# A change to a kernel

A Trainium2 kernel in Tile. Each change is traced through the code before it is run; then its result is given, and at the end why.

## The inputs

From the reference program:

~~~python
D_MODEL = 1024
BATCH = 1
SEQ = 256
DEPTH = 1
CHUNK = 64
Q_BLOCK = 128
EPS = 1e-6
FOX_HEADS = 4
FOX_DIM = 128
GDN_HEADS = 4
GDN_DK = 128
GDN_DV = 128
GDN_CONV = 4
SB_HEADS = 4
SB_DIM = 128
MEM_TOKENS = 256
MEM_HEADS = 4
MEM_DIM = 128
D_FF = 2816
FFN_CONV = 3
N_BRANCH = 3
FOX_W = FOX_HEADS * FOX_DIM
GDN_KW = GDN_HEADS * GDN_DK
GDN_VW = GDN_HEADS * GDN_DV
SB_W = SB_HEADS * SB_DIM
MEM_W = MEM_HEADS * MEM_DIM
IN_SPLITS = (
    FOX_W, FOX_W, FOX_W, FOX_HEADS,
    GDN_KW, GDN_KW, GDN_VW, GDN_HEADS, GDN_HEADS, GDN_VW,
    SB_W, SB_W, SB_W,
    N_BRANCH * D_MODEL,
)
N_IN = sum(IN_SPLITS)
D_MIX = D_MODEL
N_ATTN_HEADS = 8
ATTN_HEAD_DIM = 64
D_ATTN = N_ATTN_HEADS * ATTN_HEAD_DIM
D_POOL = D_MIX - D_ATTN
POOL_WINDOWS = (2, 4, 8, 16)
N_POOL_GROUPS = len(POOL_WINDOWS)
POOL_GROUP_DIM = D_POOL // N_POOL_GROUPS
D_IN = 3 * D_ATTN + D_POOL
MOBA_BLOCK = 256
MOBA_TOPK = 3
Q_CHUNK = 32
N_MEM = 256
XA_HEADS = 4
XA_HEAD_DIM = D_MODEL // XA_HEADS
def setup_inputs(seed=0):
    out = dict(first_inputs(seed))
    for name, value in second_inputs(seed + 1).items():
        if name != "x":
            out[name + "_2"] = value
    return out
def setup_inputs(seed=0):
    import zlib
    import numpy as np
    out = dict(_drawn_inputs(seed))
    spreads = {}
    factors = {'norm_mix': 3.277,
     'fox_qnorm': 8.0,
     'fox_knorm': 8.0,
     'gdn_onorm': 6.936,
     'gate_bias': 8.0,
     'norm_xq': 8.0,
     'norm_mem': 8.0,
     'mq_norm': 8.0,
     'mk_norm': 8.0,
     'norm_ffn': 12.602,
     'ffn_conv_b': 24.774,
     'ffn1_pre_g_2': 64.0,
     'ffn1_post_g_2': 64.0,
     'mix_pre_g_2': 48.081,
     'pool_scale_2': 56.432,
     'mix_post_g_2': 54.945,
     'xa_pre_g_2': 8.0,
     'mem_g_2': 6.633,
     'xa_post_g_2': 63.22,
     'ffn2_pre_g_2': 64.0,
     'ffn2_post_g_2': 64.0}
    for name, (base, spread) in spreads.items():
        noise = np.random.default_rng([zlib.crc32(name.encode()), seed]).standard_normal(out[name].shape)
        drawn = base * np.exp(spread * noise) if base else spread * noise
        out[name] = __import__('jax').numpy.asarray(drawn.astype(out[name].dtype))
    for name, factor in factors.items():
        out[name] = (out[name] * factor).astype(out[name].dtype)
    return out
~~~

## The kernel

This version passes the check below. Parts that the changes do not touch are left out, as marked.

~~~python
import numpy as np
import concourse.bass as bass
import concourse.tile as tile
from concourse import mybir
F32 = mybir.dt.float32
F32R = mybir.dt.float32r
AF = mybir.ActivationFunctionType
ALU = mybir.AluOpType
AX = mybir.AxisListType
PSUM = bass.MemoryType.PSUM
P = 128
T = 256
D = 1024
DFF = 2816
NFF = DFF // P
NEG = -1.0e30
PRINT = True
EST = {}
SPLIT_AHEAD = 4
RAWS = 3
PMM = 3
SPLIT_SURE = 3
LAZY = 0.2
HEADS = 2
LIMIT = {"s2": 6, "pat": 5}
SLACK = 0.15
LN_EXP = "natural_log_exp_and_others"
def columns(entries):
    out, n = {}, 0
    for name, w in entries:
        out[name] = (n, w)
        n += w
    return out, n
VEC, NVEC = columns((
    ("eps1", 1), ("eps128", 1), ("eps4", 1), ("sgn", 1), ("rowbias", 1), ("alog", 1), ("norm_mix", 8),
    ("ones", P),
    ("norm_xq", 8), ("norm_mem", 8), ("norm_ffn", 8),
    ("ffn1_pre_g_2", 8), ("ffn1_post_g_2", 8), ("mix_pre_g_2", 8), ("mix_post_g_2", 8),
    ("xa_pre_g_2", 8), ("mem_g_2", 8), ("xa_post_g_2", 8), ("ffn2_pre_g_2", 8),
    ("ffn2_post_g_2", 8),
    ("gate_bias", 24), ("ffn_conv", 3 * 2 * NFF), ("ffn_conv_b", 2 * NFF), ("gdn_conv", 48),
    ("fox_qnorm", 1), ("fox_knorm", 1), ("mq_norm", 1), ("mk_norm", 1), ("gdn_onorm", 1),
    ("pool_scale_2", 4),
))
NVEC0 = VEC["ones"][0]
CON, NCON = columns((
    ("ident", P), ("rst", T), ("m1l", P), ("u1", P), ("uinc", P),
    ("y2", 64), ("y4", 64), ("y8", 64), ("y16", 64), ("y32", 64),
    ("negtri", P), ("negones", P), ("sb01", P), ("sbneg", 384),
    ("foxm", 384), ("alibi", 384), ("cnt", 4 * 16),
))
def const_tables():
    c = np.zeros((P, NCON), np.float32)
    def put(name, a):
        o, w = CON[name]
        c[:, o:o + w] = np.asarray(a, np.float32).reshape(P, w)
    i = np.arange(P)
    r, q = i[:, None], i[None, :]
    put("ident", r == q)
    rst = np.zeros((P, T))
    rst[0:4] = 1
    rst[64:68] = (np.arange(T) % 64 != 0)[None]
    put("rst", rst)
    put("m1l", (r // 2 == q // 2) & (r == q + 1))
    put("u1", (r // 2 == q // 2) & (q == r + 1))
    for s in (2, 4, 8, 16, 32):
        even = i[(i // s) % 2 == 0][None, :]
# ... lines 68 to 78 left out
    t = np.arange(16)
    put("cnt", np.broadcast_to(np.stack([1.0 / np.minimum(t + 1, w) for w in (2, 4, 8, 16)])
                               .astype(np.float32)[None], (P, 4, 16)))
    return c
class Pace:
    HOP = 0.13
    def __init__(self, nc):
# ... lines 86 to 97 left out
        self.vector = Queue(self, nc.vector, "dve")
        self.gpsimd = Queue(self, nc.gpsimd, "pool")
        self.sync = Queue(self, nc.sync, "dma")
    @staticmethod
    def cells(ap):
        row = ap.ap[0][0]
        lo = ap.offset % row if row else 0
        hi = lo + sum(s * (n - 1) for s, n in list(ap.ap)[1:])
        return ap.tensor.name, lo // 64, hi // 64
    def ready(self, *aps):
        t = 0.0
        for ap in aps:
            n, a, b = self.cells(ap)
            d = self.due.get(n, {})
            t = max([t] + [d.get(i, 0.0) for i in range(a, b + 1)])
        return t
    def issue(self, eng, op, args, kwargs):
        aps = [a for a in list(args) + list(kwargs.values()) if hasattr(a, "tensor")]
        if eng == "dma":
            out = args[0]
            n = 1
# ... lines 119 to 123 left out
        else:
            size = lambda a: int(np.prod([w for _, w in list(a.ap)[1:]]))
            n = max(size(a) for a in aps) if aps else 0
            cols = sum(1 for a in aps[1:] if size(a) == 1 and n > 1)
            start = max(self.free[eng], self.ready(*aps[1:]) + self.HOP if len(aps) > 1 else 0.0)
            if eng == "pe":
                n = size(args[0])
                rate = 1.2 if op == "transpose" else 2.4 if args[1].dtype == F32R else 0.6
                cost = n / rate + 2
                if op == "matmul":
                    cost = max(cost, size(args[1]) / (1.2 if rate > 1 else 0.6) + 1)
                start = max(self.free[eng], self.ready(*(args[1:3] if op == "matmul" else args[1:2])) + self.HOP)
            elif op == "preload_act_table_set":
                cost = 1283
            elif eng == "act":
                cost = 95 + n / 1.2 + 90 * cols
            elif eng == "dve":
                cost = 70 + n / 0.96 + 60 * cols
            else:
                cost = 46 if op == "memset" and n < 64 else 150 + n * 2.1
            if aps:
                start = max(start, self.base.get(args[0].tensor.name, 0.0))
            if eng == "pe":
                cost *= self.clock(start)
            end = start + cost / 1e3
            self.free[eng] = end
            if eng == "pe":
                end += 0.1
        outs = [args[0]] if args and hasattr(args[0], "tensor") else []
# ... lines 153 to 165 left out
    def clock(self, t):
        self.idles = [(a, b) for a, b in self.idles if b > t - 4.0]
        if t - self.free["pe"] > 0.05:
            self.idles.append((self.free["pe"], t))
        idle = sum(b - max(a, t - 4.0) for a, b in self.idles)
        if idle > 2.1:
            self.cold = 2
        elif idle < 0.4:
            self.cold = 1
        return self.cold
    def begin(self, tile, t):
        self.base[tile.tensor.name] = t
        return tile
    def tile(self, key, bufs, t):
        ring = self.rings.setdefault(key, [])
        if len(ring) >= bufs and key[1] in ("wh", "wl", "raw", "pmm", "sq", "rb", "s1", "row"):
            self.base[t.tensor.name] = self.used.get(ring[-bufs], 0.0) + self.HOP
        ring.append(t.tensor.name)
        return t
class Tiles:
    def __init__(self, pace, pool, bufs):
        self.pace, self.pool, self.bufs = pace, pool, bufs
    def tile(self, shape, dt, tag=None, bufs=None, name=None):
        kw = {k: v for k, v in (("tag", tag), ("bufs", bufs)) if v is not None}
        return self.pace.tile((id(self), tag or name), bufs or self.bufs, self.pool.tile(shape, dt, name=name, **kw))
class Queue:
    def __init__(self, pace, engine, name):
        self.pace, self.engine, self.eng = pace, engine, name
    def __getattr__(self, op):
        fn = getattr(self.engine, op)
        def call(*args, **kwargs):
            self.pace.issue(self.eng, op, args, kwargs)
            r = fn(*args, **kwargs)
            if PRINT:
                EST[r.ins.name] = self.pace.span
            return r
        return call
class Job:
    def __init__(self, loads, ncols, act, done, kind="a", need=None, full=None, ready=None, rev=False, late_lo=False):
        self.loads = loads
        self.ncols = ncols
# ... lines 207 to 209 left out
        self.need = need
        self.full = full
        self.ready = ready
        self.ps = None
# ... lines 214 to 217 left out
        k0 = 0
        for name, c, nk in loads:
            for ka in range(0, nk, kper):
                kb = min(nk, ka + kper)
                self.pieces.append({"src": (name, c, ka * ncols, kb * ncols), "k": (k0 + ka, k0 + kb)})
            k0 += nk
        if rev:
            self.pieces.reverse()
class Thread:
    def __init__(self, gen):
        self.gen, self.due = gen, 0.0
class Stream:
    def __init__(self, K):
        self.K = K
        self.pace = K.nc
        self.threads = []
        self.pending = []
        self.ld = self.sp = self.ahead = 0
        self.pcs = []
    def spawn(self, gen):
        th = Thread(gen)
        self.threads.append(th)
        self.advance(th)
        return th
    def advance(self, th):
        self.pace.last = 0.0
        try:
            t = next(th.gen)
        except StopIteration:
            self.threads.remove(th)
            return
        th.due = self.pace.last if t is None else t
    def join(self, *gens):
        ths = [self.spawn(g) for g in gens]
        while any(t in self.threads for t in ths):
            yield
    def step(self):
        self.pace.now = max(self.pace.now, self.pace.free["pe"])
        for th in list(self.threads):
            if th in self.threads and th.due <= self.pace.now + SLACK:
                self.advance(th)
        self.flush()
        if self.sp < self.ahead and max(self.pace.free["act"], self.pace.free["dve"]) <= self.pace.now + LAZY:
            self.split_to(self.sp + 1)
    def flush(self):
        while self.pending:
            j = self.pending[0]
            if j.ready is not None and not (j.ready.v is not None and self.pace.ready(j.ready.v) <= self.pace.now + SLACK):
                break
            self.pending.pop(0)
            j.done(j.ps)
# ... lines 269 to 283 left out
    def set_jobs(self, jobs):
        self.pcs = []
        for g in jobs:
            g = g if isinstance(g, list) else [g]
            for i in range(max(len(j.pieces) for j in g)):
                self.pcs += [(j, j.pieces[i]) for j in g if i < len(j.pieces)]
    def split_to(self, n):
        while self.sp < min(n, len(self.pcs)):
            self.load_to(self.sp + 1)
            self.K.split_weight(self.pcs[self.sp][1])
            self.sp += 1
            if self.ahead:
                self.load_to(self.sp + RAWS)
    def load_to(self, n):
        while self.ld < min(n, len(self.pcs)):
            self.K.load_weight(self.pcs[self.ld][1])
            self.ld += 1
    def run(self):
        begun = []
        for i, (job, pc) in enumerate(self.pcs):
            self.ahead = min(i + SPLIT_AHEAD, len(self.pcs))
            self.split_to(i + SPLIT_SURE)
            for cond, at in ((job.need, job.pieces[0]), (job.full, job.pieces[-1])):
                if cond is not None and pc is at:
                    self.idle(cond)
# ... lines 309 to 323 left out
class Kern:
    def __init__(self, tc, pools, aps):
        self.tc = tc
        self.nc = Pace(tc.nc)
        self.p = {n: Tiles(self.nc, pool, bufs) for n, (pool, bufs) in pools.items()}
        self.w = aps
        self.n = 0
        self.live = {k: [0.0] * m for k, m in LIMIT.items()}
    def nm(self, s):
        self.n += 1
        return f"{s}_{self.n}"
    def V(self, name, j=0):
        o, _ = VEC[name]
        return self.vec[:, o + j:o + j + 1]
    def ones(self):
        o, w = VEC["ones"]
        return self.vec[:, o:o + w]
    def C(self, name):
        o, w = CON[name]
        return self.con[:, o:o + w]
    def a4(self, dt=F32, tag="a4"):
        bufs = {"a4": 12, "g": 12, "sg": 2}[tag]
        return self.p["a"].tile([P, 4, T], dt, tag=tag, bufs=bufs, name=self.nm(tag))
    def g4(self):
        return self.a4(F32, "g")
    def room(self, **n):
        for k, m in n.items():
            while True:
                t = sorted(self.live[k])
                if len(t) >= m and t[m - 1] <= self.nc.now + SLACK:
                    break
                yield t[m - 1] if len(t) >= m else None
    def drop(self, **n):
        for k, m in n.items():
            self.live[k] += [self.nc.last + self.nc.HOP] * m
    def take(self, k):
        t = min(self.live[k])
        self.live[k].remove(t)
        return t
    def s2(self):
        t = self.take("s2")
        return self.nc.begin(self.p["s2"].tile([P, 2, T], F32, tag="s2", name=self.nm("s2")), t)
    def s1(self, tag="s1"):
        w = 16 + T if tag == "row" else T
        return self.p["s1"].tile([P, w], F32, tag=tag, name=self.nm(tag))
    def tiny(self, w):
        return self.p["tiny"].tile([P, w], F32, tag=f"tiny{w}", name=self.nm("tiny"))
    def pmm(self):
        return self.p["pmm"].tile([P, 2, T], F32, tag="pmm", name=self.nm("pmm"))
    def pat(self):
        t = self.take("pat")
        return self.nc.begin(self.p["pat"].tile([P, 512], F32, tag="pat", name=self.nm("pat")), t)
    def mm(self, out, lhsT, rhs, start, stop):
        return self.nc.tensor.matmul(out, lhsT, rhs, start=start, stop=stop, skip_group_check=True)
    def tt(self, out, a, b, op, eng=None):
        (eng or self.nc.vector).tensor_tensor(out, a, b, op=op)
    def table(self, name):
        self.nc.scalar.preload_act_table_set(name)
    def load_weight(self, pc):
        name, c, a, b = pc["src"]
        raw = self.p["raw"].tile([P, 1024], F32, tag="raw", name=self.nm("raw"))
        pc["raw"] = raw[:, :b - a]
        self.nc.sync.dma_start(pc["raw"], self.w[name][c][:, a:b])
    def split_weight(self, pc):
        _, _, a, b = pc["src"]
        m = b - a
        hi = self.p["wh"].tile([P, 1024], F32R, tag="wh", name=self.nm("wh"))[:, :m]
        lo = self.p["wl"].tile([P, 1024], F32R, tag="wl", name=self.nm("wl"))[:, :m]
        self.nc.scalar.activation(hi, pc["raw"], AF.Copy)
        self.nc.vector.tensor_tensor(lo, pc["raw"], hi.bitcast(F32), op=ALU.subtract)
        pc["hl"] = hi, lo
    def products(self, job, pc):
        nt = job.ncols // P if job.kind == "a" else 2
        if job.ps is None:
            job.ps = [self.pmm() for _ in range((nt + 1) // 2)]
        act = job.act()
        hi, lo = pc["hl"]
        ka, kb = pc["k"]
        first, last = pc is job.pieces[0], pc is job.pieces[-1]
        for i in ((0, 1, 2) if job.late_lo else (0, 2, 1)):
            for n in range(nt):
                out = job.ps[n // 2][:, n % 2, :]
                for k in range(ka, kb):
                    xh, xl = act(k)
                    if job.kind == "a":
                        s = (k - ka) * job.ncols + n * P
                        a, b = (lo if i == 1 else hi)[:, s:s + P], (xl if i == 2 else xh)
# ... lines 411 to 417 left out
    def new_act(self, nk, tag="a4"):
        n4 = (nk + 3) // 4
        his = [self.a4(F32R, tag) for _ in range(n4)]
        los = [self.a4(F32R, tag) for _ in range(n4)]
        def act(k):
            return his[k // 4][:, k % 4, :], los[k // 4][:, k % 4, :]
        return act
    def split_hi(self, act, k, src, g=None):
        if g is None:
            self.nc.scalar.activation(act(k)[0], src, AF.Copy)
        else:
            self.nc.scalar.activation(act(k)[0], src, AF.Copy, scale=g)
    def split_lo(self, act, k, src, g=None, eng=None):
        hi, lo = act(k)
        if g is None:
            self.tt(lo, src, hi.bitcast(F32), ALU.subtract, eng)
        else:
            self.nc.vector.scalar_tensor_tensor(lo, src, g, hi.bitcast(F32), op0=ALU.mult, op1=ALU.subtract)
    def split(self, act, k, src, g=None, lo_eng=None):
        self.split_hi(act, k, src, g)
        self.split_lo(act, k, src, g, lo_eng)
    def sq_begin(self):
        return {"acc": None, "left": 4, "adds": 2}
    def sq_add(self, st, src):
        q = self.p["sq"].tile([P, 2, T], F32, tag="sq", name=self.nm("sq"))
# ... lines 443 to 450 left out
        yield
        self.nc.gpsimd.tensor_tensor(st["acc"], st["acc"], q, op=ALU.add)
        st["adds"] -= 1
    def sq_rows(self, st, box, eps="eps1", scale=1.0 / D, urgent=False, col=False):
# ... lines 455 to 459 left out
        else:
            yield nc.ready(st["last"])
            nc.gpsimd.tensor_tensor(st["acc"], st["acc"], st["last"], op=ALU.add)
            one = self.s1()
            nc.gpsimd.tensor_tensor(one, st["acc"][:, 0, :], st["acc"][:, 1, :], op=ALU.add)
            parts = [one]
            yield
        yield from self.room(pat=1)
        ps = self.pat()
# ... lines 469 to 480 left out
        rb = self.p["rb"].tile([P, T + 2], F32, tag="rb", name=self.nm("rb"))
# ... lines 482 to 485 left out
    def headnorm(self, src, dst, g, scale, eps, a=0, b=4):
        nc = self.nc
        js = [slice(i, i + 2) for i in range(a, b, 2)]
        yield from self.room(s2=len(js))
# ... lines 490 to 508 left out
        yield
    def rb2(self, rb, n=2):
        return rb[:, None, 0:T].to_broadcast([P, n, T])
    def softmax_pv(self, src, kind, causal, scale, vs, outs):
# ... lines 513 to 524 left out
        yield from self.room(s2=1)
# ... lines 526 to 536 left out
        yield from self.room(pat=1)
# ... lines 538 to 544 left out
        yield from self.room(s2=1)
# ... lines 546 to 553 left out
        yield from self.room(pat=1)
# ... lines 555 to 562 left out
    def split_c(self, act, k, src):
        self.split_hi(act, k, src)
        yield
        self.split_lo(act, k, src)
        self.drop(pat=1)
def fox_head(K, h, q, k, v, crow, y):
    nc = K.nc
    yield from K.room(pat=1)
    ps = K.pat()
# ... lines 572 to 576 left out
    yield from K.room(s2=1)
    t = K.s2().rearrange("p a b -> p (a b)")[:, :384]
    nc.vector.scalar_tensor_tensor(t, ps[:, :384], P ** -0.5, K.C("foxm"), op0=ALU.mult, op1=ALU.add)
    K.drop(pat=1)
    po = []
    def outs():
        po.append(K.pat())
        return [(po[0][:, :T], 0)]
# ... lines 585 to 589 left out
    yield from K.room(pat=1)
    ps = K.pat()
# ... lines 592 to 595 left out
    yield from K.room(s2=2)
# ... lines 597 to 607 left out
    K.drop(s2=2)
    yield
    yield from K.room(s2=1)
    a = flat(K.s2())
    K.tt(a, z, K.C("sbneg"), ALU.add)
    K.drop(pat=1)
# ... lines 614 to 616 left out
    yield from K.room(pat=1)
# ... lines 618 to 620 left out
    K.drop(s2=1)
    yield
    yield from K.split_c(y, h, po[:, :T])
def mem_head(K, h, q, k, v, y):
    yield from K.room(pat=1)
    ps = K.pat()
    for qb in range(2):
        K.mm(ps[:, qb * T:qb * T + T], q[:, h, qb * P:qb * P + P], k[:, h, :], True, True)
    po = []
    def outs():
        po.append(K.pat())
        return [(po[0][:, :T], 0)]
    yield from K.softmax_pv(ps, "pat", False, P ** -0.5, lambda kb, j: v[:, kb, h * P:h * P + P], outs)
    yield from K.split_c(y, h, po[0][:, :T])
# ... lines 635 to 638 left out
    yield from K.room(pat=1)
    ps = K.pat()
# ... lines 641 to 643 left out
    yield from K.room(s2=1)
    t = K.s2().rearrange("p a b -> p (a b)")[:, :384]
    nc.vector.scalar_tensor_tensor(t, K.C("alibi"), 2.0 ** -(hh + 1), ps[:, :384], op0=ALU.mult, op1=ALU.add)
    K.drop(pat=1)
    def outs():
        if not po:
            po.append(K.pat())
        return [(po[0][hs, :T], 0)]
# ... lines 652 to 654 left out
    yield from K.room(pat=1)
    ps = K.pat()
# ... lines 657 to 661 left out
    def outs():
        po.append(K.pat())
        return [(po[0][:, j * T:j * T + T], j) for j in range(2)]
# ... lines 665 to 670 left out
    K.drop(pat=1)
class Gdn:
    def __init__(self, K):
        self.K = K
        self.gated = False
    def rows(self, ps, rb):
        K, nc = self.K, self.K.nc
        R = slice(0, 68)
# ... lines 679 to 693 left out
        self.cf = K.p["c"].tile([4, T], F32, name="cf")
        nc.vector.tensor_scalar(self.cf, c[0:4], -float(P) ** 0.5, None, op0=ALU.mult)
        tl = K.s1("row")[:, :T]
        G = slice(64, 68)
# ... lines 698 to 703 left out
    def v8(a):
        return a.rearrange("p h (t m) -> p (h t) m", t=2)
    def gates(self):
        K, nc = self.K, self.K.nc
        c, tl, v8 = self.c, self.tl, self.v8
        ident = K.C("ident")
        yield from K.room(pat=1)
# ... lines 711 to 716 left out
        cols = K.p["tiny"].tile([P, 4, 4, 2], F32, tag="cols", bufs=1, name=K.nm("cols"))
        pcv = pc.rearrange("p (a t m) -> p a m t", a=2, t=2)
        lb, gc, be, tail = (cols[:, i] for i in range(4))
# ... lines 720 to 722 left out
        K.drop(pat=1)
        nc.vector.tensor_tensor(be, lb, gc, op=ALU.add)
        yield
        ecol = K.p["tiny"].tile([P, 4, 4, 2], F32, tag="ecol", bufs=1, name=K.nm("ecol"))
# ... lines 727 to 729 left out
        yield from K.room(pat=1)
# ... lines 731 to 736 left out
        self.egl = K.p["tiny"].tile([P, 4, 4], F32, tag="egl", bufs=1, name=K.nm("egl"))
        nc.scalar.activation(self.egl, pg[:, :16].rearrange("p (h n) -> p h n", h=4), AF.Exp)
        K.drop(pat=1)
# ... lines 740 to 774 left out
    def conv(self, ypad, j, tap0, dst):
        K, nc = self.K, self.K.nc
        w = lambda h, i: K.V("gdn_conv", tap0 + h * 4 + i)
        for h in (2 * j, 2 * j + 1):
            nc.scalar.activation(dst[:, h, :], ypad[:, h, 4:260], AF.Copy, scale=w(h, 3))
        yield
        for i in (2, 1, 0):
            for h in (2 * j, 2 * j + 1):
                o = dst[:, h, :]
                nc.vector.scalar_tensor_tensor(o, ypad[:, h, 1 + i:257 + i], w(h, i), o, op0=ALU.mult, op1=ALU.add)
        yield
    def main(self, q, k, v):
        K, nc, v8 = self.K, self.K.nc, self.v8
# ... lines 788 to 834 left out
        for s in (2, 4, 8, 16, 32):
            halves = lambda a: a.rearrange("p i (b two s) -> p i b two s", two=2, s=s)
            flat = lambda a: a.rearrange("p i b s -> p (i b) s")
            Y = K.g4()
# ... lines 839 to 870 left out
        U, WT = K.g4(), K.g4()
# ... lines 872 to 884 left out
        O = K.g4()
        vn = K.g4().rearrange("p h (t m) -> p h t m", t=2)
        U4 = U.rearrange("p h (t m) -> p h t m", t=2)
        S = None
        for n in range(4):
# ... lines 890 to 922 left out
            if n < 3:
# ... lines 924 to 932 left out
                S = Sn
# ... lines 934 to 938 left out
        K.drop(s2=1)
# ... lines 940 to 943 left out
    def __init__(self):
        self.v = None
    def ready(self):
        return self.v is not None
def model(K, aps):
    nc = K.nc
    p = K.p
    st = K.st = Stream(K)
    jobs = []
    x = p["x"].tile([P, 8, T], F32, tag="x", name="x")
    done = set()
    has = lambda *names: (lambda: all(n in done for n in names))
    def job(loads, ncols, act, cb, **kw):
        jobs.append(Job(loads, ncols, act, cb, **kw))
    def weave(n):
        jobs[-n:] = [jobs[-n:]]
    def wait(*names):
        while not all(n in done for n in names):
            yield
    def group(name, n, cb):
        left = [n]
        def f(ps, j):
            cb(ps, j)
            done.add(f"{name}.{j}")
            left[0] -= 1
            if left[0] == 0:
                done.add(name)
        return f
    def mark(gen, name):
        yield from gen
        done.add(name)
    def fm(w, c0, n, act, rb, dst, name, scale=None, **kw):
        def put(ps, j):
            if scale is None:
                K.tt(dst(2 * j), ps[0], K.rb2(rb.v), ALU.mult)
            else:
                for i in range(2):
                    nc.vector.scalar_tensor_tensor(dst(2 * j)[:, i, :], ps[0][:, i, :], scale, rb.v[:, 0:T],
                                                   op0=ALU.mult, op1=ALU.mult)
        g = group(name, n, put)
        def one(j):
            job([(w, c0 + j, 8)], 256, lambda: act.v, lambda ps: g(ps, j), ready=rb, **kw)
        return one
    def tm(w, c0, n, act, rb, dst, name, **kw):
        def put(ps, j):
            for t in range(2):
                nc.scalar.activation(dst(j)[:, t, :], ps[0][:, t, :], AF.Copy, scale=rb.v[:, T + t:T + t + 1])
        g = group(name, n, put)
        def one(j):
            job([(w, c0 + j, 8)], 256, lambda: act.v, lambda ps: g(ps, j), kind="b", ready=rb, **kw)
        return one
    class Lazy:
        def __init__(self, make):
            self.make, self.t = make, None
        def __call__(self):
            if self.t is None:
                self.t = self.make()
            return self.t
    def pair_of(*lz):
        return lambda n: lz[n // 4]()[:, n % 4:n % 4 + 2, :]
    def tm_of(lz):
        return lambda j: lz().rearrange("p (t a) b -> p t (a b)", t=2)[:, :, 256 * j:256 * j + 256]
    def residual(loads_of, n, act, gain, need=None, full=None, col=False):
        nact, rb, sq = Box(), Box(), K.sq_begin()
        box = Box()
        left = [n]
        def part(q, m):
# ... lines 1011 to 1023 left out
            yield from K.sq_add(sq, xs)
        def cb(ps, j):
            if j == 0:
                K.table(LN_EXP)
                st.spawn(K.sq_rows(sq, rb, col=col))
            st.spawn(part(ps[0], 2 * j))
        for j in range(n):
            job(loads_of(j), 256, lambda: act.v, lambda ps, j=j: cb(ps, j), need=need, full=full)
        return nact, rb
    def post(loads_of, act, post_g, half, next_gain, need=None, full=None, col=False, rev=False, weave_n=0):
        nact, rb, sq = Box(), Box(), K.sq_begin()
        f = [Lazy(lambda: K.a4(tag="sg")) for _ in range(2)]
        fs = lambda n: f[n // 2]()[:, 2 * (n % 2):2 * (n % 2) + 2, :]
        xs = lambda n: x[:, 2 * n:2 * n + 2, :]
        left = [4]
        def chain():
            r, sq2 = Box(), K.sq_begin()
            yield from K.sq_rows(sq, r, "eps4" if half else "eps1", (4.0 if half else 1.0) / D, urgent=True)
            a = K.new_act(8) if next_gain else None
            if next_gain:
                st.spawn(K.sq_rows(sq2, rb, col=col))
            yield nc.ready(r.v)
            for n in (2, 3):
                K.tt(fs(n), fs(n), K.rb2(r.v), ALU.mult, nc.gpsimd)
            K.tt(fs(0), fs(0), K.rb2(r.v), ALU.mult)
            def finish(n):
                for i in range(2):
                    K.split_hi(a, 2 * n + i, x[:, 2 * n + i, :], K.V(next_gain, 2 * n + i))
                yield
                for i in range(2):
                    K.split_lo(a, 2 * n + i, x[:, 2 * n + i, :], K.V(next_gain, 2 * n + i))
                left[0] -= 1
                if left[0] == 0:
                    nact.v = a
                yield from K.sq_add(sq2, xs(n))
            left[0] = 4
            for n in range(4):
                K.tt(xs(n), xs(n), fs(n), ALU.add)
                if n == 0:
                    K.tt(fs(1), fs(1), K.rb2(r.v), ALU.mult)
                yield nc.ready(xs(n))
                if next_gain:
                    st.spawn(finish(n))
                else:
                    nc.sync.dma_start(aps["out"][:, 2 * n:2 * n + 2, :], xs(n))
        def part(q, n):
            for i in range(2):
                m = 2 * n + i
                nc.scalar.activation(f[m // 4]()[:, m % 4, :], q[:, i, :], AF.Copy, scale=K.V(post_g, m))
            yield from K.sq_add(sq, q)
        def cb(ps, n):
            if n == 0:
                K.table(LN_EXP)
            if left[0] == 1:
                st.spawn(K.sq_add(sq, ps[0]))
                for i in range(2):
                    m = 2 * n + i
                    nc.scalar.activation(f[m // 4]()[:, m % 4, :], ps[0][:, i, :], AF.Copy, scale=K.V(post_g, m))
                st.spawn(chain())
            else:
                st.spawn(part(ps[0], n))
            left[0] -= 1
        for n in range(4):
            job(loads_of(n), 256, lambda: act.v, lambda ps, n=n: cb(ps, n), need=need, full=full, rev=rev)
            if n + 1 == weave_n:
                weave(weave_n)
        return nact, rb
    def down_loads(w):
        return lambda n: [(w, 3 * n + i, nk) for i, nk in enumerate((8, 8, 6))]
# ... lines 1093 to 1099 left out
    def start_part(js):
        for j in js:
            for i in range(2):
                K.split(x0, 2 * j + i, x[:, 2 * j + i, :], K.V("norm_mix", 2 * j + i))
    G = Gdn(K)
# ... lines 1105 to 1107 left out
        def th():
            yield
            yield from G.conv(K.ypad, j, 16 * i, (gq, gk, gv)[i]())
            if i == 2 and j == 1:
                K.table("silu_and_others")
                for lz in (gk, gq, gv):
                    for b in range(2):
                        nc.scalar.activation(lz()[:, 2 * b:2 * b + 2, :], lz()[:, 2 * b:2 * b + 2, :], AF.Silu)
                K.table(LN_EXP)
                done.add("silu")
                st.spawn(mark(G.main(gq(), gk(), gv()), "gdn"))
        st.spawn(th())
    def small_in(ps):
        def th():
            yield from G.rows(ps[0], xrb.v)
            yield from G.gates()
        st.spawn(th())
    sq_, sk_, sv_ = (Lazy(K.a4) for _ in range(3))
    yc, ya, yb = Box(), Box(), Box()
    def make(box, n, tag="a4"):
        if box.v is None:
            box.v = K.new_act(n, tag)
        return box.v
    def tok(lz):
        return lz().rearrange("p (t a) b -> p t (a b)", t=2)
    job([("w_small", 0, 8)], 128, lambda: xact.v, small_in, ready=xrb)
    jq = fm("w_in", 8, 2, xact, xrb, pair_of(sq_), "sq", scale=P ** -0.5)
    jk = fm("w_in", 10, 2, xact, xrb, pair_of(sk_), "sk")
    jv = tm("w_in", 12, 2, xact, xrb, tm_of(sv_), "sv")
    def jg(i, j):
        job([("w_in", 2 * i + j, 8)], 256, lambda: xact.v, lambda ps: gdn_in(ps, i, j), ready=xrb)
# ... lines 1139 to 1150 left out
    def stick_pair(j):
        yield from wait(f"sv.{j}", "silu")
        y = make(yc, 4)
        for h in (2 * j, 2 * j + 1):
            yield from turn(stick_head(K, h, sq_(), sk_(), tok(sv_), y))
            done.add(f"stick{h}")
    heads = [0]
    def turn(gen):
        while heads[0] >= HEADS:
            yield
        heads[0] += 1
        yield from gen
        heads[0] -= 1
    sgb = {}
    def gates(b):
        sg = [Lazy(lambda: K.a4(tag="sg")) for _ in range(2)]
        sgb[b] = sg
        left = [4]
        dst = pair_of(*sg)
        def cb(ps, j):
            K.tt(dst(2 * j), ps[0], K.rb2(xrb.v), ALU.mult)
            left[0] -= 1
            if left[0] == 0:
                done.add(f"raw{b}")
        for j in range(4):
            job([("w_in", 20 + 4 * b + j, 8)], 256, lambda: xact.v, lambda ps, j=j: cb(ps, j))
# ... lines 1177 to 1223 left out
    jq = fm("w_in", 14, 2, xact, xrb, pair_of(fq), "fq")
    jk = fm("w_in", 16, 2, xact, xrb, pair_of(fk), "fk")
    jv = tm("w_in", 18, 2, xact, xrb, tm_of(fv), "fv")
# ... lines 1227 to 1238 left out
    def fox_pair(j):
        yield from wait(f"fq.{j}", f"fk.{j}")
        yield nc.ready(fq()[:, 2 * j:2 * j + 2, :], fk()[:, 2 * j:2 * j + 2, :])
        yield from st.join(*(K.headnorm(t(), t(), K.V(g), 1.0 / P, "eps1", 2 * j, 2 * j + 2)
                             for t, g in ((fq, "fox_qnorm"), (fk, "fox_knorm"))))
        yield from wait(f"fv.{j}")
        y = make(ya, 4)
        for h in (2 * j, 2 * j + 1):
            yield from turn(fox_head(K, h, fq(), fk(), tok(fv), G.cf, y))
            done.add(f"fox{h}")
    def yb_out():
        yield from wait("gdn", "gzs")
        O = G.O
        yb.v = K.new_act(4, "g")
        yield nc.ready(O, gz())
        for h in range(0, 4, 2):
            K.tt(O[:, h:h + 2, :], O[:, h:h + 2, :], gz()[:, h:h + 2, :], ALU.mult)
        for h in range(4):
            yield nc.ready(O[:, h, :])
            K.split_hi(yb.v, h, O[:, h, :])
        for h in range(4):
            yield nc.ready(yb.v(h)[0])
            K.split_lo(yb.v, h, O[:, h, :])
        done.add("yb")
    def load_mem(name, gain, tag):
        act, rb = Box(), Box()
        def th():
            a = K.new_act(8, tag)
            s = K.sq_begin()
            st.spawn(K.sq_rows(s, rb, col=True))
            for j in range(4):
                yield from K.room(s2=1)
# ... lines 1271 to 1273 left out
                for i in range(2):
                    K.split_hi(a, 2 * j + i, src[:, i, :], K.V(gain, 2 * j + i))
                yield
                for i in range(2):
                    K.split_lo(a, 2 * j + i, src[:, i, :], K.V(gain, 2 * j + i))
                yield from K.sq_add(s, src)
                K.drop(s2=1)
# ... lines 1281 to 1285 left out
    def mem_k(n0, n, **kw):
        fm("w_mkv", n0, n, m1act, m1rb, lambda t: mk()[:, 2 * n0 + t:2 * n0 + t + 2, :], f"mk{n0}",
           need=m1act.ready, **kw)(0)
    xk = [Lazy(K.a4) for _ in range(2)]
    xv = [Lazy(K.a4) for _ in range(2)]
    def xa_kv(c):
        if c < 4:
            d = pair_of(*xk)
            fm("xa_wkv_2", c, 1, m2act, m2rb, lambda t: d(2 * c), f"xkv{c}", need=m2act.ready)(0)
        else:
            d = tm_of(xv[(c - 4) // 2])
            tm("xa_wkv_2", c, 1, m2act, m2rb, lambda j: d(c % 2), f"xkv{c}", need=m2act.ready)(0)
    mem_k(0, 1)
    mem_k(1, 1)
    mix("w_ob", yb, 1, ("yb",), False, True)
    act, rb = residual(lambda j: [("w_out", j, 8)], 4, mact, "norm_xq", need=has("mixed"))
    xa_kv(0)
    jq = fm("w_mq", 0, 2, act, rb, pair_of(mq), "mq", need=act.ready)
    jv = tm("w_mkv", 2, 2, m1act, m1rb, tm_of(mv), "mv")
    ym = Box()
    def mk_norm():
        yield from wait("mk0", "mk1")
        yield nc.ready(mk())
        yield from K.headnorm(mk(), mk(), K.V("mk_norm"), 1.0 / P, "eps1")
    def mem_pair(j):
        yield from wait(f"mq.{j}")
        yield nc.ready(mq()[:, 2 * j:2 * j + 2, :])
        yield from K.headnorm(mq(), mq(), K.V("mq_norm"), 1.0 / P, "eps1", 2 * j, 2 * j + 2)
        yield from wait("mkn", f"mv.{j}")
        y = make(ym, 4)
        def head(h):
            yield from turn(mem_head(K, h, mq(), mk(), tok(mv), y))
            done.add(f"mem{h}")
        yield nc.ready(mq()[:, 2 * j:2 * j + 2, :], mk())
        for h in (2 * j, 2 * j + 1):
            st.spawn(head(h))
    jq(0)
    jv(0)
    jq(1)
    jv(1)
    xa_kv(1)
    xa_kv(2)
    act, rb = residual(lambda j: [("w_mo", j, 4)], 4, ym, "norm_ffn", need=has("mem0", "mem1"), full=has("mem2", "mem3"))
    xa_kv(3)
    def ffn(w, act, rb, unit, name):
        h = Box()
        def cb(ps, j):
            if h.v is None:
                K.table("silu_and_others")
                h.v = K.new_act(NFF, "g")
            st.spawn(mark(unit(ps[0], j, h.v, rb.v), f"{name}{j}"))
        for j in range(NFF):
            job([(w, j, 8)], 256, lambda: act.v, lambda ps, j=j: cb(ps, j), need=act.ready, ready=rb)
        return h
    def conv_unit(ps, j, h, r):
        yp = K.ypad[:, 2 * (j % 2):2 * (j % 2) + 2, :]
        K.tt(yp[:, :, 4:260], ps, K.rb2(r), ALU.mult)
        yield
        yield from K.room(s2=1)
        u = K.s2()
        w = lambda i, k: K.V("ffn_conv", (i * NFF + j) * 3 + k)
        for i in range(2):
            nc.scalar.activation(u[:, i, :], yp[:, i, 4:260], AF.Identity, scale=w(i, 2),
                                 bias=K.V("ffn_conv_b", i * NFF + j))
        yield
        for k in (1, 0):
            for i in range(2):
                nc.vector.scalar_tensor_tensor(u[:, i, :], yp[:, i, 2 + k:258 + k], w(i, k), u[:, i, :],
                                               op0=ALU.mult, op1=ALU.add)
        yield
        yield from gate_unit(u, j, h)
    def swiglu_unit(ps, j, h, r):
        u = K.s2()
        K.tt(u, ps, K.rb2(r), ALU.mult)
        yield
        yield from gate_unit(u, j, h)
    def gate_unit(u, j, h):
        nc.scalar.activation(u[:, 0, :], u[:, 0, :], AF.Silu)
        yield
        nc.gpsimd.tensor_tensor(u[:, 0, :], u[:, 0, :], u[:, 1, :], op=ALU.mult)
        yield
        K.split_hi(h, j, u[:, 0, :])
        yield
        K.split_lo(h, j, u[:, 0, :], eng=nc.gpsimd)
        K.drop(s2=1)
    h = ffn("w_up", act, rb, conv_unit, "up")
    act, rb = residual(down_loads("w_down"), 4, h, "ffn1_pre_g_2", need=has("up17"), full=has("up21"))
    xa_kv(4)
    h = ffn("ffn1_w_up_2", act, rb, swiglu_unit, "up1")
    act, rb = post(down_loads("ffn1_w_down_2"), h, "ffn1_post_g_2", True, "mix_pre_g_2",
                   need=has("up117"), full=has("up121"), col=True)
    xa_kv(5)
    xa_kv(6)
    q2, k2, v2 = (Lazy(K.g4) for _ in range(3))
    yact = Box()
    jq = fm("w_in_2", 0, 2, act, rb, pair_of(q2), "q2", scale=0.125, need=act.ready)
    jk = fm("w_in_2", 2, 2, act, rb, pair_of(k2), "k2")
    jv = tm("w_in_2", 4, 2, act, rb, tm_of(v2), "v2")
    pool_left = [4]
    for j in range(2):
        jq(j)
        jk(j)
        jv(j)
    def moba(hh, po, ended):
        yield from wait(f"q2.{hh // 4}", f"k2.{hh // 4}", f"v2.{hh // 4}")
        j = hh // 4
        yield nc.ready(q2()[:, 2 * j:2 * j + 2, :], k2()[:, 2 * j:2 * j + 2, :])
        y = make(yact, 8, "g")
        yield from turn(moba_head(K, hh, q2(), k2(), tok(v2), po, ended))
        if len(ended) == 2:
            yield from K.split_c(y, hh // 2, po[0][:, :T])
            done.add(f"moba{hh // 2}")
    def pool_unit(p0, g, r):
        w = 2 << g
        row = lambda: K.s1("row")
        cur = row()
        nc.gpsimd.memset(cur[:, 0:16], 0.0)
        K.tt(cur[:, 16:], p0, r[:, 0:T], ALU.mult)
        yield
        pin = K.s1()
        nc.scalar.activation(pin, cur[:, 16:], AF.Copy)
        d = 1
        while d < w:
            nxt = row()
            nc.gpsimd.memset(nxt[:, 0:16], 0.0)
            nc.gpsimd.tensor_tensor(nxt[:, 16:], cur[:, 16:], cur[:, 16 - d:16 + T - d], op=ALU.add)
            cur = nxt
            d *= 2
        yield
        cnt = K.C("cnt").rearrange("p (g t) -> p g t", g=4)[:, g, :]
        dd = row()
        nc.vector.tensor_tensor(dd[:, 0:16], cur[:, 16:32], cnt, op=ALU.mult)
        nc.vector.tensor_scalar(dd[:, 16:T], cur[:, 32:], 1.0 / w, None, op0=ALU.mult)
        yield
        nc.gpsimd.tensor_tensor(pin, dd[:, 0:T], pin, op=ALU.subtract)
        yield
        yield from K.room(pat=1)
        pp = K.pat()
        K.mm(pp[:, :T], K.poolw[:, g, :], pin, True, True)
        yield
        y = row()[:, :T]
        nc.scalar.activation(y, pp[:, :T], AF.Copy, scale=K.V("pool_scale_2", g))
        K.drop(pat=1)
        a = make(yact, 8, "g")
        K.split_hi(a, 4 + g, y)
        yield
        K.split_lo(a, 4 + g, y)
        pool_left[0] -= 1
        if pool_left[0] == 0:
            done.add("pool")
    def pool_cb(ps, j):
        def both():
            for i in range(2):
                yield from pool_unit(ps[0][:, i, :], 2 * j + i, rb2.v)
        st.spawn(both())
    rb2 = rb
    for j in range(2):
        job([("w_in_2", 6 + j, 8)], 256, (lambda a: lambda: a.v)(act), lambda ps, j=j: pool_cb(ps, j))
    act, rb = post(lambda n: [("w_out_2", n, 8)], yact, "mix_post_g_2", False, "xa_pre_g_2",
                   need=has("pool"), full=has("moba0", "moba1", "moba2", "moba3"), rev=True, weave_n=3)
    xa_kv(7)
    xq = [Lazy(K.g4) for _ in range(2)]
    yx = Box()
    jq = fm("xa_wq_2", 0, 4, act, rb, pair_of(*xq), "xq", need=act.ready)
    for j in range(4):
        jq(j)
    def xa(hh):
        yield from wait(f"xq.{hh}")
        y = make(yx, 8, "g")
        tq = lambda m: xq[m // 4]()[:, m % 4, :]
        tk = lambda m: xk[m // 4]()[:, m % 4, :]
        tv = lambda hh: tok(xv[hh // 2])[:, :, 256 * (hh % 2):256 * (hh % 2) + 256]
        yield nc.ready(tq(2 * hh), tq(2 * hh + 1))
        yield from turn(xa_head(K, hh, tq, tk, tv, y))
        done.add(f"xa.{hh}")
    act, rb = post(lambda n: [("xa_wo_2", n, 8)], yx, "xa_post_g_2", False, "ffn2_pre_g_2",
                   need=has("xa.0", "xa.1"), full=has("xa.2", "xa.3"), weave_n=3)
    h = ffn("ffn2_w_up_2", act, rb, swiglu_unit, "up2")
    post(down_loads("ffn2_w_down_2"), h, "ffn2_post_g_2", True, None, need=has("up217"), full=has("up221"))
    def after(names, gen):
        yield from wait(*names)
        yield from gen()
    pos = [[] for _ in range(4)]
    ends = [[] for _ in range(4)]
    st.threads += [Thread(g) for g in (
        stick_pair(0), stick_pair(1), sigmoids(2, "stick0", "stick1", "stick2", "stick3"),
        fox_pair(0), fox_pair(1), sigmoids(0, "fox0", "fox1", "fox2", "fox3"), yb_out(), sigmoids(1),
        after(["mixw_oa"], m1load), after(["raw1"], m2load), mark(mk_norm(), "mkn"), mem_pair(0), mem_pair(1),
        *(moba(hh, pos[hh // 2], ends[hh // 2]) for hh in range(8)), *(xa(hh) for hh in range(4)),
    )]
    st.set_jobs(jobs)
    st.load_to(1)
    start_part((0,))
    st.split_to(1)
    start_part((1,))
    for j in range(2, 4):
        nc.sync.dma_start(x[:, 2 * j:2 * j + 2, :], aps["xT"][:, 2 * j:2 * j + 2, :])
    st.load_to(2)
    nc.sync.dma_start(K.vec[:, NVEC0:], aps["vec"][:, NVEC0:])
    start_part((2, 3))
    st.split_to(2)
    for j in range(4):
        st.spawn(K.sq_add(xsq, x[:, 2 * j:2 * j + 2, :]))
    st.load_to(3)
    nc.sync.dma_start(K.con, aps["con"])
    nc.sync.dma_start(K.poolw, aps["pool_w"])
    st.spawn(K.sq_rows(xsq, xrb, col=True))
    st.run()
def build(tc, aps):
    from contextlib import ExitStack
    nc = tc.nc
    with ExitStack() as es:
        pool = lambda name, bufs, **kw: es.enter_context(tc.tile_pool(name=name, bufs=bufs, **kw))
        bufs = {"x": 1, "c": 1, "a": 12, "s2": 6, "s1": 3, "tiny": 8, "sq": 4, "rb": 4, "wh": 4, "wl": 4, "raw": 3,
                "pmm": 3, "pat": 5}
        pools = {n: (pool(n, b, **({"space": PSUM} if n in ("pmm", "pat") else {})), b) for n, b in bufs.items()}
        K = Kern(tc, pools, aps)
        c = K.p["c"]
        K.vec = c.tile([P, NVEC], F32, name="vec")
        K.con = c.tile([P, NCON], F32, name="con")
        K.poolw = c.tile([P, 4, P], F32, name="poolw")
        K.ypad = c.tile([P, 4, 260], F32, name="ypad")
        with tc.manual_schedule():
            nc.gpsimd.memset(K.ypad[:, :, 0:4], 0.0)
            model(K, aps)
            if PRINT: print('EST', K.nc.free)
def pack(w, tiles, ncols, ksplit=None):
# ... lines 1513 to 1527 left out
def layout(inp):
    a = {k: np.asarray(v) for k, v in inp.items()}
    out = {}
    def fm(v):
        return np.ascontiguousarray(v[0].T.reshape(8, P, T).transpose(1, 0, 2))
    out["xT"], out["memT"], out["memT_2"] = fm(a["x"]), fm(a["mem"]), fm(a["mem_2"])
    vec = np.zeros((P, NVEC), np.float32)
    def put(name, v):
        o, w = VEC[name]
        vec[:, o:o + w] = v
# ... lines 1538 to 1566 left out
    for name in ("w_oa", "w_ob", "w_oc", "w_mo"):
        out[name] = pack(a[name][0], list(range(8)), 256)
    for name in ("w_out", "w_mq", "w_mkv", "w_in_2", "w_out_2", "xa_wq_2", "xa_wkv_2", "xa_wo_2"):
        out[name] = pack(a[name][0], list(range(a[name].shape[2] // P)), 256)
    inter = [t for j in range(NFF) for t in (j, NFF + j)]
# ... lines 1572 to 1578 left out
def kernel(**inputs):
# ... lines 1580 to 1584 left out
    for name, a in arrays.items():
        aps[name] = nc.dram_tensor(name, a.shape, mybir.dt.from_np(a.dtype), kind="ExternalInput").ap()
    aps["out"] = nc.dram_tensor("out_0_dram", (P, 8, T), F32, kind="ExternalOutput").ap()
# ... lines 1588 to 1593 left out
~~~

## The check

Each version is built for the chip and then run in the instruction-level simulator with its race detector on. The run must end, and the outputs must be finite and agree with the reference within bounds. A version can fail by a data race, a semaphore race, a deadlock, NaN or inf, wrong values, a read of memory that it has not written, or a refusal by the build. The simulator fills memory that was never written with NaN and refuses most reads of bytes that still belong to an earlier tile. Tile gives a tile its slot at its first write; tiles of one tag take their slots in the order in which the code first writes them, while other ready work may be reordered; a deadlock over slots is found when the kernel is built.

## Change 1, to the kernel above

~~~diff
--- before.py
+++ after.py
@@ -22,6 +22,7 @@
 SPLIT_SURE = 3
 LAZY = 0.2
 HEADS = 2
+MOBA_ORDER = "q0 k0 v0 q1 k1 v1 p0 p1"
 LIMIT = {"s2": 6, "pat": 5}
 SLACK = 0.15
 LN_EXP = "natural_log_exp_and_others"
@@ -365,7 +366,7 @@
         return self.nc.begin(self.p["s2"].tile([P, 2, T], F32, tag="s2", name=self.nm("s2")), t)
     def s1(self, tag="s1"):
         w = 16 + T if tag == "row" else T
-        return self.p["s1"].tile([P, w], F32, tag=tag, name=self.nm(tag))
+        return self.p["s1"].tile([P, w], F32, tag=tag, bufs=4 if tag == "row" else 3, name=self.nm(tag))
     def tiny(self, w):
         return self.p["tiny"].tile([P, w], F32, tag=f"tiny{w}", name=self.nm("tiny"))
     def pmm(self):
@@ -1379,13 +1380,9 @@
     q2, k2, v2 = (Lazy(K.g4) for _ in range(3))
     yact = Box()
     jq = fm("w_in_2", 0, 2, act, rb, pair_of(q2), "q2", scale=0.125, need=act.ready)
-    jk = fm("w_in_2", 2, 2, act, rb, pair_of(k2), "k2")
-    jv = tm("w_in_2", 4, 2, act, rb, tm_of(v2), "v2")
+    jk = fm("w_in_2", 2, 2, act, rb, pair_of(k2), "k2", need=act.ready)
+    jv = tm("w_in_2", 4, 2, act, rb, tm_of(v2), "v2", need=act.ready)
     pool_left = [4]
-    for j in range(2):
-        jq(j)
-        jk(j)
-        jv(j)
     def moba(hh, po, ended):
         yield from wait(f"q2.{hh // 4}", f"k2.{hh // 4}", f"v2.{hh // 4}")
         j = hh // 4
@@ -1397,50 +1394,47 @@
             done.add(f"moba{hh // 2}")
     def pool_unit(p0, g, r):
         w = 2 << g
-        row = lambda: K.s1("row")
-        cur = row()
-        nc.gpsimd.memset(cur[:, 0:16], 0.0)
-        K.tt(cur[:, 16:], p0, r[:, 0:T], ALU.mult)
+        eng = nc.vector if g > 1 else nc.gpsimd
+        a, b = K.s1("row"), K.s1("row")
+        for t in (a, b):
+            nc.gpsimd.memset(t[:, 0:16], 0.0)
+        K.tt(a[:, 16:], p0, r[:, 0:T], ALU.mult)
         yield
         pin = K.s1()
-        nc.scalar.activation(pin, cur[:, 16:], AF.Copy)
+        nc.scalar.activation(pin, a[:, 16:], AF.Copy)
+        yield nc.ready(a)
         d = 1
         while d < w:
-            nxt = row()
-            nc.gpsimd.memset(nxt[:, 0:16], 0.0)
-            nc.gpsimd.tensor_tensor(nxt[:, 16:], cur[:, 16:], cur[:, 16 - d:16 + T - d], op=ALU.add)
-            cur = nxt
+            eng.tensor_tensor(b[:, 16:], a[:, 16:], a[:, 16 - d:16 + T - d], op=ALU.add)
+            a, b = b, a
             d *= 2
         yield
         cnt = K.C("cnt").rearrange("p (g t) -> p g t", g=4)[:, g, :]
-        dd = row()
-        nc.vector.tensor_tensor(dd[:, 0:16], cur[:, 16:32], cnt, op=ALU.mult)
-        nc.vector.tensor_scalar(dd[:, 16:T], cur[:, 32:], 1.0 / w, None, op0=ALU.mult)
-        yield
-        nc.gpsimd.tensor_tensor(pin, dd[:, 0:T], pin, op=ALU.subtract)
+        nc.vector.tensor_tensor(b[:, 0:16], a[:, 16:32], cnt, op=ALU.mult)
+        nc.vector.tensor_scalar(b[:, 16:T], a[:, 32:], 1.0 / w, None, op0=ALU.mult)
+        nc.vector.tensor_tensor(pin, b[:, 0:T], pin, op=ALU.subtract)
         yield
         yield from K.room(pat=1)
         pp = K.pat()
         K.mm(pp[:, :T], K.poolw[:, g, :], pin, True, True)
         yield
-        y = row()[:, :T]
+        y = a[:, :T]
         nc.scalar.activation(y, pp[:, :T], AF.Copy, scale=K.V("pool_scale_2", g))
         K.drop(pat=1)
-        a = make(yact, 8, "g")
-        K.split_hi(a, 4 + g, y)
-        yield
-        K.split_lo(a, 4 + g, y)
+        act = make(yact, 8, "g")
+        K.split_hi(act, 4 + g, y)
+        yield
+        K.split_lo(act, 4 + g, y)
         pool_left[0] -= 1
         if pool_left[0] == 0:
             done.add("pool")
-    def pool_cb(ps, j):
-        def both():
+    def jp(j, rb=rb):
+        def cb(ps, j):
             for i in range(2):
-                yield from pool_unit(ps[0][:, i, :], 2 * j + i, rb2.v)
-        st.spawn(both())
-    rb2 = rb
-    for j in range(2):
-        job([("w_in_2", 6 + j, 8)], 256, (lambda a: lambda: a.v)(act), lambda ps, j=j: pool_cb(ps, j))
+                st.spawn(pool_unit(ps[0][:, i, :], 2 * j + i, rb.v))
+        job([("w_in_2", 6 + j, 8)], 256, (lambda a: lambda: a.v)(act), lambda ps: cb(ps, j), need=act.ready, ready=rb)
+    for c in MOBA_ORDER.split():
+        {"q": jq, "k": jk, "v": jv, "p": jp, "x": xa_kv}[c[0]](int(c[1]))
     act, rb = post(lambda n: [("w_out_2", n, 8)], yact, "mix_post_g_2", False, "xa_pre_g_2",
                    need=has("pool"), full=has("moba0", "moba1", "moba2", "moba3"), rev=True, weave_n=3)
     xa_kv(7)
~~~

### Trace

1. The diff, hunk by hunk.
 - A new string `MOBA_ORDER` holds eight job names.
 - `s1()` passes `bufs=4` for tag "row" (272 fp32 = 1088 B) and 3 for tag "s1".
 - `jk` and `jv` gain `need=act.ready`, and the loop that called jq, jk, jv goes.
 - `pool_unit` takes two row tiles `a`, `b` and swaps them instead of taking a new row per doubling. The adds go to `eng` (Pool for g 0 and 1, DVE for g 2 and 3), the subtract moves from Pool to DVE, and `y` reuses `a`.
 - `pool_cb`/`both` become `jp`, which spawns both units of a job at once and adds `need` and `ready`.
 - The dispatch loop calls the jobs from the string.

2. Names and closures. The order "q0 k0 v0 q1 k1 v1 p0 p1" equals the old one: the old loop gave q, k, v for j=0, then for j=1, then the two pool jobs. `jp(j, rb=rb)` binds `rb` when defined, before `act, rb = post(...)` rebinds it. `(lambda a: lambda: a.v)(act)` binds `act` when `jp` is called, also before the rebinding. `rb2` is removed as a variable, and the printed remaining uses are the method `K.rb2`. Inside `pool_unit`, the new local `act` comes from `make(yact, 8, "g")` and does not disturb the outer one. The "x" entry of the dispatch dictionary is not selected by any token.

3. Does the added `need` create a wait that nothing satisfies? `act.ready` is `self.v is not None`, set by `finish` in the ffn1 `post`. q0 already waits on the same condition, so it holds before k0 is reached. `ready=rb` delays the callback until `rb.v` exists and is near ready, and q0 to v1 use the same gate. The unit reads `rb.v` inside `cb`, after that gate, so no None reaches `r[:, 0:T]`.

4. Window arithmetic. Both pads `[:, 0:16]` are zeroed by Pool, then `a[:, 16:]` receives 256 values.
 - g=0, w=2: one trip, d=1, `b[16:272] = a[16:272] + a[15:271]`, swap.
 - g=2, w=8: d=1, 2, 4, three trips.
 - g=3, w=16: d=1, 2, 4, 8. The last reads `a[8:264]`, reaching only zeroed pad columns.
 Each trip reads one tile and writes the other, so no in-place overlap arises. Neither pad is written inside the loop. The values are those of the old chain.

5. Tail of the unit. `b[:, 0:16] = a[:, 16:32]*cnt` and `b[:, 16:256] = a[:, 32:272]/w`: 16 and 240 elements, so `b[:, 0:T]` is fully written before the subtract reads it. For g=0, `b` is the original tile, whose columns 16 on were read by the ScalarE copy into `pin`. That read precedes the overwrite in the code, and Tile tracks the write-after-read. `y = a[:, :T]` overwrites `a` after its readers on DVE, again a tracked dependency. No unwritten byte is read.

6. Legality. All operands of the adds and the subtract are SBUF fp32 starting at partition 0, legal on DVE and Pool. The first `K.tt` reads `p0` in PSUM on DVE as its only PSUM input. The Trainium skill bars GpSimd from PSUM; Pool touches only rows. Two `K.tt` on one PSUM bank both sit on DVE, so no second engine reads that bank with them. The DVE instruction chain reads just-written data, which the Trainium skill says needs a semaphore; Tile generates it.

7. SBUF bytes, since one row adds 1088.
 - x 8192; c: vec 495 columns = 1980 (1984 padded), con 2688 columns = 10752, poolw 2048, ypad 4160, cf 1024: 19968.
 - a: 26 x 4096 = 106496; s2 12288; s1 3 x 1024 + 4 x 1088 = 7424.
 - sq 8192; rb 4 x 1056 = 4224; wh and wl 32768; raw 12288.
 - cols, ecol, egl: 320.
 The sum is 212160. The Trainium skill gives 224 KiB less 16 KiB scratch, about 208 KiB, leaving about 700 for the `tiny{w}` tags. The widths asked of `tiny` are in left-out lines (softmax_pv and others); at 8 slots of a padded 32 B each, two widths fit. The total cannot be closed from the printed lines, so it stays a risk and not a finding.

8. Row slots: can a fifth row block the units that hold the first four? p0's callback takes a0, b0 (u0) and a1, b1 (u1), filling four slots. p1's callback takes a2, b2, a3, b3. With code order per engine, u2's `memset` on Pool and `K.tt(a...)` on DVE wait for releases. If u0 had not yet issued its DVE subtract, DVE would wait on itself, a cycle.

9. What must be issued before p1's callback? For g=0 after one swap, a0 is last used by the subtract and b0 by `split_lo`. For g=1 after two swaps, b1 ends at the subtract and a1 at `split_lo`. a3 is the third claim, so besides a0 and b1 one `split_lo` must already be in the DVE stream. b3 may then wait on Pool, because u1's remaining work is on PE, ACT and DVE, not Pool.

10. Times by the code's own model, from the end of p0.
 - u0: `K.tt` ends near 0.6 us, the Pool add (150 + 256 x 2.1 = 688 ns) near 1.4, the three DVE operations near 2.3, later with a 1.14 us weight subtract in front.
 - Its fp32 matmul (about 0.43 us) ends near 3 to 4, ACT copy and split_hi follow, and `split_lo` is issued near 4 to 5.
 - u1's two Pool adds end near 2.8, and its subtract is issued near 3.
 - p1 is 3 x 2 x 8 = 48 matmuls of 256 columns at about 109 ns, 5.2 us, plus the units' own fp32 matmuls and the moba heads' PE work between them.
 The callback of p1 therefore falls after the three releases, with a margin of perhaps one to a few microseconds. A shortage in `room(pat=1)` could narrow it; the moba_head body is partly left out, so its pat holding cannot be counted.

11. `pin` uses tag "s1" with three slots, and u3's is the fourth. It needs u0's pin, released by u0's matmul, which by step 10 is issued well before p1 ends. No cycle appears. The pmm tile is now read by both units at once at the callback, so it is held for less time than when the second unit ran after the first.

12. yact order. Pool and moba both call `make(yact, 8, "g")`, creating four "g" tiles once. The three q2, k2, v2 tiles plus four make seven of twelve, and the preceding h tiles end with the ffn1 down jobs, whose result `act` needs. `pool_left` counts four `split_lo` calls and then adds "pool", which the post jobs wait on.

13. Weighing. Values, initialization and legality close. Two risks remain, both possible and neither shown. One is the row-slot cycle if p1's callback preceded u0's finish, answered by 48 matmuls against u0's chain. The other is the about 700 bytes left for `tiny`. The riskiest new access is u3's `K.tt(a[:, 16:], p0, ...)` into a reused row slot, closed by u0's `K.split_lo(act, 4 + g, y)` being issued earlier. The forecast is a pass.

Verdict before the run: it passes the check (chance of passing: 64 in 100).

### Result

The version passed the check.

## Why change 1 passed

A near version deadlocked:

~~~text
DeadlockException: Deadlock detected!
Tile row_1358_10036 (needed by I-10038, InstMemset from kernel.py::199) is waiting for a slot of tag 'row' of pool 's1' (bufs=3); all of that tag's slots are held by row_1355_10030, row_1356_10031, row_1357_10035.
Tile raw_1387_10174 (needed by I-10175, InstDMACopy from kernel.py::199) is waiting for a slot of tag 'raw' of pool 'raw' (bufs=3); all of that tag's slots are held by raw_1354_9998, raw_1361_10044, raw_1372_10097.
If the tiles on a line above must be live at the same time, raise bufs= for their tag or give some of them another tag.
  line 1582, in kernel: with tile.TileContext(nc) as tc:
~~~

From that version to this one:

~~~diff
--- before.py
+++ after.py
@@ -367,5 +367,5 @@
     def s1(self, tag="s1"):
         w = 16 + T if tag == "row" else T
-        return self.p["s1"].tile([P, w], F32, tag=tag, name=self.nm(tag))
+        return self.p["s1"].tile([P, w], F32, tag=tag, bufs=4 if tag == "row" else 3, name=self.nm(tag))
     def tiny(self, w):
         return self.p["tiny"].tile([P, w], F32, tag=f"tiny{w}", name=self.nm("tiny"))
~~~

The easiest place to break is the first pool job. `cb` spawns both units with `st.spawn(pool_unit(...))`, and `spawn` advances each to its first `yield`. Both therefore take `a, b = K.s1("row"), K.s1("row")` and issue both memsets and the first `K.tt` before either goes past that `yield`: four row tiles live at once. The line that keeps this right is `bufs=4 if tag == "row" else 3`.

The near version lacks only that line. Its message shows tag 'row' with `bufs=3`, held by `row_1355_10030`, `row_1356_10031` and `row_1357_10035`, while `row_1358_10036` waits for an InstMemset. Likely these are the first unit's pair, then the second unit's `a`, with its `b` waiting. That memset is on Pool, and for `g` 0 the first unit's single add is on Pool too (`eng = nc.vector if g > 1 else nc.gpsimd`), issued later. It sits behind the memset, and neither of the first unit's slots can come free before it has run. The raw tile waiting too is likely a consequence.

The rule, from the message and the code: tiles of one tag live together need as many `bufs`. Before the change, `both()` ran a job's two units one after the other with `yield from`, so in code order the second took its rows only after the first was done with its own. The second job reuses the four slots, and the passing build shows no cycle there.

On a chip. No chip run of this version is shown, and a pass in the simulator leaves that open.

The trace in hindsight. Step 8 counted the deciding fact: the first callback takes four rows, "filling four slots". It then moved to the second job's reuse and did not say that three slots would fail inside the first job, so step 13's riskiest access is one job late. 

The recounted sums hold: 212160 bytes against about 208 KiB leaves about 700, and 48 matmuls at about 109 ns give 5.2 us. The build settles the `tiny` doubt of step 7 and finds no row cycle for step 8. Step 10's margins were estimates, with `moba_head` partly left out; the pass confirms no cycle, not the figures.

To carry over. When two generators that used to run one after the other are spawned together, count the tiles of each tag they take before their first `yield` and compare that with the tag's `bufs`. Check also whether the release depends on later work on the queue that would block.
